# A change to a kernel

A Trainium2 kernel in raw Bass. Each change is traced through the code before it is run; then its result is given, and at the end why.

## The inputs

From the reference program:

~~~python
D_MODEL = 1024
BATCH = 1
SEQ = 1024
DEPTH = 1
CHUNK = 64
QUERY_BLOCK = 128
FOX_HEAD_DIM = 64
N_FOX_HEADS = (D_MODEL // 2) // FOX_HEAD_DIM
D_FOX = N_FOX_HEADS * FOX_HEAD_DIM
GDN_HEAD_DIM = 128
N_GDN_HEADS = (D_MODEL // 2) // GDN_HEAD_DIM
D_GDN = N_GDN_HEADS * GDN_HEAD_DIM
D_MIX = D_FOX + D_GDN
CONV_K = 4
D_FF = 4 * D_MODEL
EPS = 1e-6
PROJ_SIZES = (D_FOX, D_FOX, D_FOX, N_FOX_HEADS, D_GDN, D_GDN, D_GDN, N_GDN_HEADS, N_GDN_HEADS, D_GDN)
D_PROJ = sum(PROJ_SIZES)
kernel_name = "fox_gdn_hymba_sandwich_block"
_drawn_inputs = setup_inputs
def setup_inputs(seed: int = 0) -> dict:
    key = jax.random.key(seed)
    ks = jax.random.split(key, 16)
    f32 = jnp.float32
    def gain(k, n):
        return 1.0 + 0.1 * jax.random.normal(k, (n,), f32)
    x = jax.random.normal(ks[0], (BATCH, SEQ, D_MODEL), f32)
    pre_mix_norm = gain(ks[1], D_MODEL)
    w_in = jax.random.normal(ks[2], (D_MODEL, D_PROJ), f32) * D_MODEL ** -0.5
    fox_f_bias = 3.0 + 0.5 * jax.random.normal(ks[3], (N_FOX_HEADS,), f32)
    fox_out_norm = gain(ks[4], FOX_HEAD_DIM)
    gdn_conv_w = jax.random.normal(ks[5], (CONV_K, 3 * D_GDN), f32) * CONV_K ** -0.5
    gdn_a_log = jnp.log(jax.random.uniform(ks[6], (N_GDN_HEADS,), f32, 1.0, 16.0))
    dt = jnp.exp(jax.random.uniform(ks[7], (N_GDN_HEADS,), f32, np.log(1e-3), np.log(1e-1)))
    gdn_dt_bias = dt + jnp.log(-jnp.expm1(-dt))
    gdn_out_norm = gain(ks[8], GDN_HEAD_DIM)
    w_out = jax.random.normal(ks[9], (D_MIX, D_MODEL), f32) * D_MIX ** -0.5
    post_mix_norm = gain(ks[10], D_MODEL)
    pre_mlp_norm = gain(ks[11], D_MODEL)
    w_up = jax.random.normal(ks[12], (D_MODEL, D_FF), f32) * D_MODEL ** -0.5
    w_down = jax.random.normal(ks[13], (D_FF, D_MODEL), f32) * D_FF ** -0.5
    post_mlp_norm = gain(ks[14], D_MODEL)
    return {"x": x, "pre_mix_norm": pre_mix_norm, "w_in": w_in, "fox_f_bias": fox_f_bias,
            "fox_out_norm": fox_out_norm, "gdn_conv_w": gdn_conv_w, "gdn_a_log": gdn_a_log,
            "gdn_dt_bias": gdn_dt_bias, "gdn_out_norm": gdn_out_norm, "w_out": w_out,
            "post_mix_norm": post_mix_norm, "pre_mlp_norm": pre_mlp_norm, "w_up": w_up,
            "w_down": w_down, "post_mlp_norm": post_mlp_norm}
def setup_inputs(seed=0):
    import zlib
    import numpy as np
    out = dict(_drawn_inputs(seed))
    spreads = {}
    factors = {}
    for name, (base, spread) in spreads.items():
        noise = np.random.default_rng([zlib.crc32(name.encode()), seed]).standard_normal(out[name].shape)
        drawn = base * np.exp(spread * noise) if base else spread * noise
        out[name] = __import__('jax').numpy.asarray(drawn.astype(out[name].dtype))
    for name, factor in factors.items():
        out[name] = (out[name] * factor).astype(out[name].dtype)
    return out
~~~

## The kernel

This version passes the check below. Parts that the changes do not touch are left out, as marked.

~~~python
from contextlib import ExitStack
import itertools
import concourse.bass as bass
from concourse import mybir
F32 = mybir.dt.float32
F32R = mybir.dt.float32r
BF16 = mybir.dt.bfloat16
ALU = mybir.AluOpType
ACT = mybir.ActivationFunctionType
AX_X = mybir.AxisListType.X
P = 128
SEQ = 1024
D = 1024
KT = D // P
NT = SEQ // P
HALF = SEQ // 2
# ... lines 17 to 50 left out
HT = NT // 2
IDENT, DECAY_MASK, LEVEL_MASK = 0, 1, 2
N_CONST = 2 + LEVELS
def numbered(names):
    return {name: n + 1 for n, name in enumerate(names)}
# ... lines 56 to 75 left out
def list_prep(p):
# ... lines 77 to 102 left out
    for part in range(LANE_PARTS):
        to("dve", "lane", p, part)
# ... lines 105 to 227 left out
    before = [reader((p, w, g, l)) for w, l in {
        "X": [("TX", lev - 1)] * (lev > BASE), "TX": [("X", lev), ("XR", lev - 1)],
        "XR": [] if lev < BASE else [("TX", lev)] if lev < LEVELS - 1 else [("X", lev), ("XR", lev - 1)],
        "W": [("XR", LEVELS - 1), ("k", 0)], "U": [("XR", LEVELS - 1), ("v", 0)]}.get(what, [])]
    if what in ("fv", "z", "k", "q", "v"):
        before.append(("sp", "load", what, p))
    elif what in ("N", "A"):
        before += [("sp", "load", w, p) for w in ("k", "q")[:1 if what == "N" else 2]]
    elif (what, lev) in (("X", BASE), ("XR", BASE - 1)):
# ... lines 237 to 246 left out
        before = FOX_CHUNKS[max(FOX_CHUNK[(n, c)] - 1, 0)]
        return [("act", "exp", n)] + [(copied_by(*before), "copy") + before] * ((n, c) != (0, 0))
    if kind == "pv":
        before = [(copied_by(n, c), "copy", n, c), reader((FOX_TILES[n][0], "fv", 1, 0))]
# ... lines 251 to 253 left out
    before = [reader((n, w, c // HT, 0)) for w in "UA"] + [("pool", "qd", n), ("pool", "kd", (n, "k", 1, 0))]
# ... lines 255 to 265 left out
        before = norms_before("gdn", p - 2, 1) if what == "z" else last_state(p - 2) if what == "W" else []
# ... lines 267 to 302 left out
        before = [fill(*n)]
        if what == "v":
            before += [("pool", "power", (p, "k", g, 0))] + [fill(p - 1, "U", g, 0)] * (p >= 1)
        elif what in ("N", "A"):
# ... lines 307 to 317 left out
        before = FOX_TILES[n - 2][2] // 4
# ... lines 319 to 366 left out
    after, way = {key: [] for key in before}, {}
# ... lines 368 to 391 left out
    before = {key: follows(key) for key in keys}
# ... lines 393 to 407 left out
        for engine in ENGINES:
# ... lines 409 to 425 left out
def numbered_of(engine, *kinds):
    return numbered([item for item in ORDER[engine] if item[0] in kinds])
FILLS = [item[1] for item in ORDER["pe"] if item[0] == "fill"]
FILL = numbered(FILLS)
# ... lines 430 to 433 left out
TAIL = numbered(TAILS)
MEAN = numbered([item[1] for item in ORDER["dve"] if item[0] == "tail_mean"])
NORM_SUM = numbered_of("dve", "mean")
K_SCALE = numbered_of("dve", "scale")
FOX_RR = numbered([tail for tail in MEAN if tail[0] == "fox"])
NORMS = [item[1:] for item in ORDER["dve"] if item[0] == "tail_norm"]
NORM = numbered(NORMS)
# ... lines 441 to 445 left out
LATE_OUT = numbered(LATE_SCANS)
# ... lines 447 to 458 left out
IN_SPLIT_ORDER, IN_UP_ORDER = list(IN_BEFORE), list(IN_BEFORE)
# ... lines 460 to 462 left out
IN_UP, IN_SPLIT = numbered(IN_UP_ORDER), numbered(IN_SPLIT_ORDER)
def in_ring_of(f, i):
    if (f, i) in IN_BEFORE:
        return ("A", "X", "B", "A")[IN_BEFORE.index((f, i))]
# ... lines 467 to 482 left out
def in_c(f, what):
    return 5 * f + IN_C_ORDER.index(what) + 1
CONV_OPS = [(side, n, tap) for side in range(2) for n in range(2) for tap in range(1, TAPS)]
CONV_SHARE = ((0, 2), (2, 4), (4, 6), (6, 8), (8, 10), (10, 11), (11, 12))
def conv_count(f, done):
    return len(CONV_OPS) * CONV_PAIRS.index(f) + done
# ... lines 489 to 494 left out
def build(nc, x, pre_mix_norm, w_in, fox_f_bias, fox_out_norm, gdn_conv_w, gdn_a_log,
# ... lines 496 to 502 left out
    with ExitStack() as ctx:
# ... lines 504 to 510 left out
        HK = KT // 2
# ... lines 512 to 639 left out
        def tokens(n):
            return slice(HALO + n * HALF, HALO + (n + 1) * HALF)
# ... lines 642 to 744 left out
        I_S_ORDER = (5, 6, 7, 3)
        I_BT = numbered([(5, 0), (3, 0), (5, 1), (3, 1), (6, 0), (7, 0), (6, 1), (7, 1), (4, 2)])
        BT_PARTS = (slice(0, 3 * P), slice(3 * P, 4 * P), slice(0, 4 * P))
# ... lines 748 to 758 left out
        POST = numbered(POST_ORDER)
        def x_banks(t):
            return banks(6 if t % 2 == 0 else 2, 2)
        def i_bank(f, which):
            return banks(4 * (f % 2) + "abcd".index(which))
        def i_s_count(f, i):
            return 4 * f + I_S_ORDER.index(i) + 1
        def i_weights(f, i):
# ... lines 767 to 773 left out
            return i_s[:, I_S_ORDER.index(i), :, :]
# ... lines 775 to 808 left out
        h_raw = placed("h_raw", 77952, [P, KT, HALF])
        h_b22 = placed("h_b22", 94336, [P, HK, HALF])
        h_t1 = placed("h_t1", 102528, [P, HK, HALF])
# ... lines 812 to 824 left out
        bt_raw = {6: h_raw[:, 0:HK, :], 7: h_t3[:, :, :], 5: h_t1[:, :, :], 4: h_raw[:, HK:KT, :], 3: h_b22[:, :, :]}
# ... lines 826 to 830 left out
        s_w = placed("s_w", 135296, [P, 4, HK, P])
# ... lines 832 to 855 left out
        m_turned = sem("m_turned")
# ... lines 857 to 862 left out
        y_done = sem("y_done")
# ... lines 864 to 867 left out
        h2_raw_ready = sem("h2_raw_ready")
        h2_lo_ready = sem("h2_lo_ready")
        t1_ready = sem("t1_ready")
        t24_ready = sem("t24_ready")
        bt_hi_ready = sem("bt_hi_ready")
        bt_lo_ready = sem("bt_lo_ready")
        s_ready = sem("s_ready")
        u_hi_ready = sem("u_hi_ready")
        u_lo_ready = sem("u_lo_ready")
# ... lines 877 to 896 left out
            return banks(6, 2) if t == 1 else fox_s
        def out_banks(t):
            return banks(2 * (t % 2), 2)
        NPRE = 3
        BEFORE = [(0, 1), (1, 1), (0, 2), (1, 2), (2, 1), (2, 2)]
# ... lines 902 to 908 stand in the diff
        UP, SPLIT = numbered(UP_ORDER), numbered(SPLIT_ORDER)
        def ring_of(f, i):
            if (f, i) in BEFORE:
                return ("A", "X", "B")[BEFORE.index((f, i)) % 3]
            return {1: "A", 2: "B"}.get(i, i)
# ... lines 914 to 918 left out
        def splits_after(f, i):
            if f + 1 == FP:
                return ()
            count, target = SPLIT[(0, 3)], 0
            for g in range(f + 1):
                for j in up_turns(g):
                    count = max(count, target)
# ... lines 926 to 932 stand in the diff
            if f % 2 == 0 and not (first and f == 2):
                return f // 2 + 1
            return {1: 1, 2: 2}[f] if first else (f - 1) // 2 + 3
        def top_slot(f, first=False):
            return 1 if first and f == 2 else f % 2
        C_ORDER = ("u2", "u3", "c22", "c22r", "c21", "c21r", "c12", "c12r")
        def c_count(f, what):
# ... lines 940 to 948 stand in the diff
            if i == 1:
                return top[:, 0:HK, :]
            if i == 2:
                return top[:, HK:KT, :]
            if i == 4:
                return bot[:, HK:KT, :]
            return s_w[:, S_ORDER.index(i), :, :]
        def wait_up_weights(eng, f, i):
# ... lines 957 to 961 left out
            else:
                eng.wait_ge(s_ready, s_count(f, i))
# ... lines 964 to 975 left out
        def wd_wait(eng, quadrant, kf):
            j = [q == quadrant and a <= kf < b for q, a, b in WD_GROUPS].index(True)
# ... lines 978 to 996 left out
        def _(sp):
# ... lines 998 to 1050 left out
            def load_c(kind, h):
# ... lines 1052 to 1057 left out
                dst = c_raw[kind] if h else c_first[kind]
                sp.dma_start(dst[:, :], proj_dram[h, KIND_ROW["G" + kind.upper()], :, :]).then_inc(c_loaded[kind], 16)
# ... lines 1060 to 1139 left out
            def load_lanes(p):
                for g in range(2):
                    sp.wait_ge(dve_prep, DVE_PREP[("read", (p, "N", g, 0))])
                for b in range(NBLOCK):
                    rows = slice(BLOCK * b, BLOCK * (b + 1))
# ... lines 1145 to 1148 left out
            def store_lanes(p):
# ... lines 1150 to 1157 left out
                for b in range(NBLOCK):
                    rows = slice(BLOCK * b, BLOCK * (b + 1))
# ... lines 1160 to 1220 left out
            def load_pair(f):
                sp.wait_ge(s_ready, s_count(f - 2, 3))
# ... lines 1223 to 1225 left out
            def store_act(f, i):
# ... lines 1227 to 1233 left out
                else:
                    tile = s_act[i]
                    sp.wait_ge(act_sums, 4 * f + (7, 5, 6, 3).index(i) + 1)
# ... lines 1237 to 1262 left out
            sp.wait_ge(s_ready, 4 * FP)
# ... lines 1264 to 1270 left out
            for n in range(4, NSTEP):
# ... lines 1272 to 1279 left out
                if n == FP:
                    sp.wait_ge(s_ready, 4 * FP)
# ... lines 1282 to 1296 left out
        def _(act):
            def x_out(t):
                act.wait_ge(x_turned, t + 1)
                turned = x_banks(t).rearrange("p (k m) -> p k m", k=KT)
                if t < HT:
                    cols = slice(t * P, (t + 1) * P)
                    nc.scalar.activation(i_ba_hi[:, :, cols], turned, ACT.Copy).then_inc(x_hi, 1)
                    nc.scalar.activation(i_raw[:, :, cols], turned, ACT.Copy).then_inc(x_raw, 1)
                else:
                    cols = slice((t - HT) * P, (t - HT + 1) * P)
# ... lines 1307 to 1319 left out
            def bt_hi_part(i, part):
                cols = BT_PARTS[part]
                tiles = HT if part else HT - 1
                if i in (6, 4):
                    act.wait_ge(x_t24, 2 * tiles)
                elif i == 5:
                    act.wait_ge(x_t1, tiles)
                elif i == 7:
                    act.wait_ge(x_lo, HT + tiles)
                else:
                    act.wait_ge(x_raw, HT + tiles)
                if i == 7 and part == 0:
                    act.wait_ge(gate_w_lo_ready, 1)
                if i == 3 and part == 0:
                    act.wait_ge(x_normed, NT)
                nc.scalar.activation(i_bt_hi[i][:, :, cols], i_bt_raw[i][:, :, cols], ACT.Copy).then_inc(x_bt_hi, 1)
            def p1_out(f):
                after(act, f, 1)
                if f >= 3:
                    act.wait_ge(i_step, in_c(f - 3, "u2"))
                elif f == 2:
                    act.wait_ge(gate_dve, 4)
                    act.wait_ge(gate_act, 5)
                nc.scalar.activation(i_p1[f % 3][:, :], i_bank(f, "a"), ACT.Copy).then_inc(i_p1_copied, 1)
# ... lines 1344 to 1351 left out
            def c11_out(f):
                after(act, f, 2)
                side_free(f)
                nc.scalar.activation(o_top[f % 2][:, tokens(0)], i_bank(f, "a"), ACT.Copy).then_inc(i_c11_copied, 1)
# ... lines 1356 to 1382 left out
            for t in range(NT):
# ... lines 1384 to 1396 left out
                if t == 6:
                    i_hi(0, 2)
                    p1_out(0)
            x_out(NT - 2)
            i_hi(1, 2)
            p1_out(1)
            bt_hi_part(5, 0)
            bt_hi_part(3, 0)
            x_out(NT - 1)
            bt_hi_part(5, 1)
            bt_hi_part(3, 1)
            for part in range(2):
                for i in (6, 7):
                    bt_hi_part(i, part)
            i_hi(0, 6)
            i_hi(0, 7)
            c11_out(0)
            c11_out(1)
            bt_hi_part(4, 2)
# ... lines 1416 to 1472 left out
            def read(name):
                p, what, g, _ = name
                s, four = p % 2, slice(4 * g, 4 * g + 4)
# ... lines 1476 to 1481 left out
                dst = {"fv": v_tok[s][:, four, :], "z": z_tok[s][:, four, :],
# ... lines 1483 to 1494 left out
                nc.scalar.activation(dst, bank4(FILL[name] - 1), ACT.Copy).then_inc(act_prep, 1)
# ... lines 1496 to 1583 left out
            for f in range(NPAIR):
                for n, i in enumerate(in_turns(f)):
                    if i == 1:
                        p1_out(f)
                    elif i == 2:
                        c11_out(f)
# ... lines 1590 to 1614 left out
            def m_hi_part(t):
                act.wait_ge(m_turned, t + 1)
# ... lines 1617 to 1627 left out
            def h2_out(t):
                act.wait_ge(h2_turned, t + 1)
                if t < HT:
                    cols = slice(t * P, (t + 1) * P)
                    turned = banks(6, 2).rearrange("p (k m) -> p k m", k=KT)
                    nc.scalar.activation(ba_hi[:, :, cols], turned, ACT.Copy).then_inc(h2_hi_ready, 1)
                    nc.scalar.activation(h_raw[:, :, cols], turned, ACT.Copy).then_inc(h2_raw_ready, 1)
                else:
                    cols = slice((t - HT) * P, (t - HT + 1) * P)
                    nc.scalar.activation(h_b22[:, :, cols], banks(7).rearrange("p (k m) -> p k m", k=HK), ACT.Copy).then_inc(h2_raw_ready, 1)
            def up_hi(f, i):
                n, r = (f, i), ring_of(f, i)
                wait_up_weights(act, f, i)
                if RING_BEFORE[n] is not None:
                    act.wait_ge(up_done, UP[RING_BEFORE[n]])
                elif r == "A":
                    act.wait_ge(out_done, NT - 1)
                elif r in ("X", "B"):
                    act.wait_ge(out_done, NT)
                elif r == 6:
                    act.wait_ge(xn_stored[1], 16 * HT)
                    act.wait_ge(h2_normed, NT)
                elif r == 7:
                    act.wait_ge(h2_turned, NT)
                elif r == 5:
                    act.wait_ge(bt_lo_ready, BT[(6, 1)])
                else:
# ... lines 1655 to 1662 stand in the diff
                    act.wait_ge(t1_ready, tiles)
                elif i == 7:
                    act.wait_ge(h2_lo_ready, HT + tiles)
                else:
# ... lines 1667 to 1672 stand in the diff
            def p1_out(f):
                act.wait_ge(up_done, UP[(f, 1)])
                if f >= 3:
                    act.wait_ge(c_step, c_count(f - 3, "u2"))
                elif f == 2:
                    act.wait_ge(xn_stored[0], 16 * HT)
                    act.wait_ge(h2_normed, NT - 1)
                nc.scalar.activation(p1_buf[f % 3][:, :], first_bank(f), ACT.Copy).then_inc(p1_copied, 1)
            def c11_out(f):
                act.wait_ge(up_done, UP[(f, 2)])
                if f >= 3:
                    act.wait_ge(act_sums, 4 * (f - 3) + 3)
                    act.wait_ge(act_stored[(f - 3) % 2], 112 * ((f - 3) // 2 + 1))
                elif f == 0:
                    act.wait_ge(xn_stored[0], 16 * HT)
                else:
                    act.wait_ge(h2_turned, NT - 1)
                nc.scalar.activation(c11[f % 3][:, :], first_bank(f), ACT.Relu).then_inc(c11_relu, 1)
                act.wait_ge(c11_relu, f + 1)
                nc.scalar.activation(c11[f % 3][:, :], c11[f % 3][:, :], ACT.Square).then_inc(c11_ready, 1)
            m_hi_part(0)
            for t in range(NT - 1):
                m_hi_part(t + 1)
                out_square(t)
                if t >= 1:
# ... lines 1698 to 1703 stand in the diff
            up_hi(0, 2)
# ... lines 1705 to 1729 stand in the diff
                    if i == 1:
                        p1_out(f)
                    elif i == 2:
                        c11_out(f)
                    for g, j in splits_after(f, i):
                        up_hi(g, j)
            def d_hi(n):
                s = d_slot(n)
                act.wait_ge(raw_loaded[n % 4], 16 * (GDN_HEADS + n // 4 + 1))
                if n == 0:
                    act.wait_ge(u_lo_ready, SPLIT[(FP - 1, 4)])
                    act.wait_ge(s_ready, 4 * FP)
# ... lines 1742 to 1814 left out
        def _(dve):
            def x_out(t):
                turned = x_banks(t).rearrange("p (k m) -> p k m", k=KT)
                if t < HT:
                    cols = slice(t * P, (t + 1) * P)
                    dve.wait_ge(x_hi, t + 1)
                    dve.wait_ge(x_raw, t + 1)
                    nc.vector.tensor_tensor(i_ba_lo[:, :, cols], turned, i_ba_hi[:, :, cols].bitcast(F32), ALU.subtract).then_inc(x_lo, 1)
                else:
                    cols = slice((t - HT) * P, (t - HT + 1) * P)
                    dve.wait_ge(x_turned, t + 1)
                    nc.vector.tensor_tensor(i_t1[:, :, cols], turned[:, 0:HK, :], i_raw[:, 0:HK, cols], ALU.subtract).then_inc(x_t1, 1)
                    dve.wait_ge(x_raw, t + 1)
                    nc.vector.tensor_tensor(i_t3[:, :, cols], i_b22[:, :, cols], turned[:, 0:HK, :], ALU.subtract).then_inc(x_lo, 1)
            def i_lo(f, i):
                r = in_ring_of(f, i)
                dve.wait_ge(i_hi_ready, IN_SPLIT[(f, i)])
                nc.vector.tensor_tensor(i_ring_lo[r][:, :, :], i_weights(f, i), i_ring_hi[r][:, :, :].bitcast(F32), ALU.subtract).then_inc(i_lo_ready, 1)
            def bt_lo_part(i, part):
                cols = BT_PARTS[part]
                dve.wait_ge(x_bt_hi, I_BT[(i, part)])
                if i == 4:
                    dve.wait_ge(gate_done, 2)
                nc.vector.tensor_tensor(i_bt_lo[i][:, :, cols], i_bt_raw[i][:, :, cols], i_bt_hi[i][:, :, cols].bitcast(F32), ALU.subtract).then_inc(x_bt_lo, 1)
# ... lines 1839 to 1859 left out
            nc.vector.tensor_tensor(gate_w_lo[:, :, :], gate_w[:, :, :], gate_w_hi[:, :, :].bitcast(F32), ALU.subtract).then_inc(gate_w_lo_ready, 1)
            bt_lo_part(5, 0)
            bt_lo_part(3, 0)
            x_out(NT - 1)
            bt_lo_part(5, 1)
            bt_lo_part(3, 1)
            for part in range(2):
                for i in (6, 7):
                    bt_lo_part(i, part)
# ... lines 1869 to 1876 left out
            bt_lo_part(4, 2)
            log_rows = slice(ROW_CUM, ROW_BETA + GDN_HEADS)
            g_rows = slice(ROW_G, ROW_G + GDN_HEADS)
            r_rows = slice(ROW_REST, ROW_REST + GDN_HEADS)
            def gates(n):
                if n == 0:
                    dve.wait_ge(gate_act, 4)
                    dve.wait_ge(gate_read, 2)
                    nc.vector.scalar_tensor_tensor(out=gate_y[log_rows, :], in0=gate_y[log_rows, :], scalar=0.0, in1=gate_u[log_rows, :],
                                                   op0=ALU.min, op1=ALU.subtract, reverse1=True).then_inc(gate_dve, 1)
# ... lines 1887 to 1896 left out
                else:
                    dve.wait_ge(gate_dve, 4)
                    by_chunk = gate_rows[g_rows, :].rearrange("p (n c) -> p n c", c=CHUNK)
                    nc.vector.tensor_tensor(gate_rows[r_rows, :].rearrange("p (n c) -> p n c", c=CHUNK),
                                            by_chunk[:, :, CHUNK - 1:CHUNK].to_broadcast([GDN_HEADS, NCHUNK, CHUNK]), by_chunk,
                                            ALU.subtract).then_inc(gate_dve, 1)
            def gates_out(half):
                dve.wait_ge(gate_turned, 2 + half)
                cols = slice(half * HT, (half + 1) * HT)
                nc.vector.tensor_copy(gates_all[:, BETA, :, cols], turned_gates(ROW_BETA)).then_inc(gates_copied, 1)
                nc.vector.tensor_scalar(gates_all[:, MINUS_G, :, cols], turned_gates(ROW_G), -1.0, None, ALU.mult).then_inc(gates_copied, 1)
            def c_out(f, i):
                after(dve, f, i)
                if i == 6:
                    dve.wait_ge(i_p1_copied, f + 1)
                    if f >= 1:
                        dve.wait_ge(i_step, in_c(f - 1, "c12"))
                    nc.vector.tensor_tensor(i_u2[:, :], i_bank(f, "b"), i_p1[f % 3][:, :], ALU.add).then_inc(i_step, 1)
                    return
                if i == 7:
                    dve.wait_ge(i_step, in_c(f, "u2"))
                    nc.vector.tensor_tensor(i_u3[:, :], i_bank(f, "c"), i_u2[:, :], ALU.add).then_inc(i_step, 1)
                    return
                if i == 5:
                    if f >= 2 and pair_is_conv(f - 2):
                        dve.wait_ge(tap0_done, 2 * CONV_PAIRS.index(f - 2) + 2)
                        dve.wait_ge(conv_step, conv_count(f - 2, len(CONV_OPS)))
                    elif f >= 2:
                        dve.wait_ge(proj_stored[f % 2], stores_of(f - 2))
                    dve.wait_ge(i_step, in_c(f, "u3"))
                    nc.vector.tensor_tensor(o_bot[f % 2][:, tokens(1)], i_bank(f, "d"), i_u3[:, :], ALU.add).then_inc(i_step, 1)
                elif i == 4:
                    nc.vector.tensor_tensor(o_bot[f % 2][:, tokens(0)], i_bank(f, "c"), i_u2[:, :], ALU.add).then_inc(i_step, 1)
                elif i == 3:
                    nc.vector.tensor_tensor(o_top[f % 2][:, tokens(1)], i_bank(f, "d"), i_u2[:, :], ALU.add).then_inc(i_step, 1)
            def conv(f, a, b):
                for op in range(a, b):
                    s, n, tap = CONV_OPS[op]
                    if n == 0 and tap == 1:
                        dve.wait_ge(tap0_done, 2 * CONV_PAIRS.index(f) + s + 1)
                    dst = conv_y[s][:, n * HALF:(n + 1) * HALF]
                    if tap > 1:
                        dve.wait_ge(conv_step, conv_count(f, op))
                    nc.vector.scalar_tensor_tensor(out=dst, in0=side(f, s)[:, n * HALF + tap:(n + 1) * HALF + tap], scalar=conv_tap(f, s, tap),
                                                   in1=dst, op0=ALU.mult, op1=ALU.add).then_inc(conv_step, 1)
            def k_lo(n):
                dve.wait_ge(k_hi_ready, n + 1)
                lower = slice(FOX_DIM, 2 * FOX_DIM)
                nc.vector.tensor_tensor(k_parts(n)[lower, :], kk_raw[lower, :], k_parts(n)[lower, :].bitcast(F32), ALU.subtract).then_inc(k_lo_ready, 1)
# ... lines 1946 to 1958 left out
            def norm_scale(name):
                p, _, g, _ = name
                four = slice(4 * g, 4 * g + 4)
# ... lines 1962 to 1976 left out
            def lane(tile, offset, *dims):
                return bass.AP(tile[:, :].tensor, offset, [[tile.shape[1], LANES]] + [list(d) for d in dims])
            def lanes(p, part):
                done = LANE_OPS * p
                if part == 0:
# ... lines 1982 to 1998 left out
                elif part == 1:
# ... lines 2000 to 2012 left out
                elif part == 2:
# ... lines 2014 to 2024 left out
            def read(name):
                p, what, g, lev = name
                s, four = p % 2, slice(4 * g, 4 * g + 4)
# ... lines 2028 to 2072 left out
            def scan_v_new(h, c):
                dve.wait_ge(scan_v, h * (NCHUNK - 1) + c)
                nc.vector.tensor_tensor(v_new[:, :], u_all[h % 2][:, c, :], scan_ps[:, 0:P], ALU.subtract).then_inc(v_new_ready, 1)
# ... lines 2076 to 2085 left out
            def mean(tail):
                what, n, half = tail
                cols = slice(half * HT, (half + 1) * HT)
# ... lines 2089 to 2141 left out
            c_out(0, 6)
            i_lo(0, 4)
            c_out(0, 7)
            i_lo(0, 3)
            for f in range(NPAIR):
                for n, i in enumerate(in_turns(f)):
                    if i > 2 and (f, i) not in ((0, 6), (0, 7)):
                        c_out(f, i)
# ... lines 2150 to 2168 left out
            def m_lo_part(t):
                dve.wait_ge(m_hi_ready, t + 1)
                nc.vector.tensor_tensor(m_lo[t % 2][:, :, :], mixed_banks(t).rearrange("p (k m) -> p k m", k=KT), m_hi[t % 2][:, :, :].bitcast(F32),
                                        ALU.subtract).then_inc(m_lo_ready, 1)
            def h2_lo_part(t):
                dve.wait_ge(h2_raw_ready, t + 1)
                cols = slice(t * P, (t + 1) * P)
                nc.vector.tensor_tensor(ba_lo[:, :, cols], banks(6, 2).rearrange("p (k m) -> p k m", k=KT), ba_hi[:, :, cols].bitcast(F32),
                                        ALU.subtract).then_inc(h2_lo_ready, 1)
            def t1_part(t):
                cols = slice((t - HT) * P, (t - HT + 1) * P)
                dve.wait_ge(h2_turned, t + 1)
                nc.vector.tensor_tensor(h_t1[:, :, cols], banks(6).rearrange("p (k m) -> p k m", k=HK), h_raw[:, 0:HK, cols],
                                        ALU.subtract).then_inc(t1_ready, 1)
            def t3_part(t):
                cols = slice((t - HT) * P, (t - HT + 1) * P)
                dve.wait_ge(h2_raw_ready, t + 1)
                nc.vector.tensor_tensor(h_t3[:, :, cols], h_b22[:, :, cols], banks(6).rearrange("p (k m) -> p k m", k=HK),
                                        ALU.subtract).then_inc(h2_lo_ready, 1)
# ... lines 2188 to 2191 left out
            def out_norm(t):
# ... lines 2193 to 2195 left out
                nc.vector.scalar_tensor_tensor(out=y_buf[t % 2][:, :], in0=out_banks(t), scalar=o_rs[:, t:t + 1], in1=post_mix_row[:, :],
                                               op0=ALU.mult, op1=ALU.mult).then_inc(y_done, 1)
            def x_new_add(t):
                dve.wait_ge(row_loaded[t % 2], 16 * (GDN_HEADS + t // 2 + 1))
                dve.wait_ge(y_done, t + 1)
                nc.vector.tensor_tensor(x_t[t % 2][:, :], x_t[t % 2][:, :], y_buf[t % 2][:, :], ALU.add).then_inc(x_new_ready, 1)
            def h2_norm(t):
                dve.wait_ge(o_power, 2 * t + 2)
                nc.vector.scalar_tensor_tensor(out=y_buf[t % 2][:, :], in0=x_t[t % 2][:, :], scalar=o_rs[:, NT + t:NT + t + 1], in1=pre_mlp_row[:, :],
                                               op0=ALU.mult, op1=ALU.mult).then_inc(h2_normed, 1)
            def up_lo(f, i):
                r = ring_of(f, i)
# ... lines 2208 to 2214 stand in the diff
            for t in range(NT - 1):
                m_lo_part(t + 1)
                out_mean(t, 0)
                if 1 <= t <= HT:
                    h2_lo_part(t - 1)
                elif t > HT:
                    t1_part(t - 1)
                out_norm(t)
                if t > HT:
                    t3_part(t - 1)
# ... lines 2225 to 2253 stand in the diff
                dve.wait_ge(c_step, c_count(f, what) - 1)
                nc.vector.scalar_tensor_tensor(out=tile[:, :], in0=tile[:, :], scalar=0.0, in1=tile[:, :], op0=ALU.max, op1=ALU.mult).then_inc(c_step, 1)
            def c_out(f, i):
                dve.wait_ge(up_done, UP[(f, i)])
                if i == 6:
                    dve.wait_ge(p1_copied, f + 1)
                    psum_add(f, "u2", "b", p1_buf[f % 3][:, :], u2_buf[:, :])
                elif i == 7:
                    dve.wait_ge(c_step, c_count(f, "u2"))
                    psum_add(f, "u3", "c", u2_buf[:, :], u3_buf[:, :])
                elif i == 5:
# ... lines 2265 to 2270 stand in the diff
                elif i == 4:
                    psum_add(f, "c21", "c", u2_buf[:, :], c21[f % 2][:, :])
                    relu_square(f, "c21r", c21[f % 2])
                elif i == 3:
                    psum_add(f, "c12", "d", u2_buf[:, :], c12[f % 2][:, :])
                    relu_square(f, "c12r", c12[f % 2])
            def d_lo(n):
                s = d_slot(n)
                dve.wait_ge(d_hi_ready, 2 * n + 1)
# ... lines 2280 to 2290 stand in the diff
            def c22_block(m):
                dve.wait_ge(d_done, 5 * FP)
                dve.wait_ge(evac_act, E_BACK + m + 1)
                nc.vector.tensor_tensor(c_bot[:, m, HALF:D], banks(4 + m), c_bot[:, m, 0:HALF], ALU.add).then_inc(evac_dve, 1)
            def c21_block(m):
# ... lines 2296 to 2350 left out
        def _(pool):
# ... lines 2352 to 2361 left out
            def x_t24_part(t):
                cols = slice((t - HT) * P, (t - HT + 1) * P)
                pool.wait_ge(x_t1, t - HT + 1)
                pool.wait_ge(x_raw, t + 1)
                nc.gpsimd.tensor_tensor(i_raw[:, 0:HK, cols], i_b22[:, :, cols], i_t1[:, :, cols], ALU.subtract).then_inc(x_t24, 1)
                pool.wait_ge(x_t24, 2 * (t - HT) + 1)
                nc.gpsimd.tensor_tensor(i_raw[:, HK:KT, cols], i_raw[:, HK:KT, cols], i_raw[:, 0:HK, cols], ALU.subtract).then_inc(x_t24, 1)
            def s_part(f, i):
                top, bot = i_top[f % 2], i_bot[f % 2]
                a11, a12, a21, a22 = top[:, 0:HK, :], top[:, HK:KT, :], bot[:, 0:HK, :], bot[:, HK:KT, :]
                dst = i_s[:, I_S_ORDER.index(i), :, :]
                if f >= 1:
                    pool.wait_ge(i_lo_ready, IN_SPLIT[(f - 1, i)])
                if i == 5:
                    pool.wait_ge(top_loaded[f % 2], 16 * (f // 2 + 1))
                    pool.wait_ge(bot_loaded[f % 2], 16 * (f // 2 + 1))
                    nc.gpsimd.tensor_tensor(dst, a21, a22, ALU.add).then_inc(i_s_ready, 1)
                elif i == 6:
                    pool.wait_ge(i_s_ready, i_s_count(f, 5))
                    nc.gpsimd.tensor_tensor(dst, i_s[:, 0, :, :], a11, ALU.subtract).then_inc(i_s_ready, 1)
                elif i == 7:
                    nc.gpsimd.tensor_tensor(dst, a11, a21, ALU.subtract).then_inc(i_s_ready, 1)
                else:
                    pool.wait_ge(i_s_ready, i_s_count(f, 6))
                    nc.gpsimd.tensor_tensor(dst, a12, i_s[:, 1, :, :], ALU.subtract).then_inc(i_s_ready, 1)
# ... lines 2387 to 2394 left out
            s_part(0, 5)
            s_part(0, 6)
            x_t24_part(NT - 1)
            s_part(0, 7)
            s_part(0, 3)
            for i in I_S_ORDER:
                s_part(1, i)
# ... lines 2402 to 2406 left out
            for f in range(2, NPAIR):
                for i in I_S_ORDER:
                    s_part(f, i)
# ... lines 2410 to 2416 left out
            def k_decayed(name):
                p, _, g, _ = name
                four = slice(4 * g, 4 * g + 4)
# ... lines 2420 to 2434 left out
            def queries(i):
# ... lines 2436 to 2440 left out
                nc.gpsimd.tensor_tensor(q_lo[i % 2][:, :], src, q_hi[i % 2][:, :].bitcast(F32), ALU.subtract).then_inc(q_ready, 1)
            def power(tail):
                what, n, half = tail
                cols = slice(half * HT, (half + 1) * HT)
# ... lines 2445 to 2449 left out
            def w_lo_part(c):
                pool.wait_ge(w_out_hi, c + 1)
                nc.gpsimd.tensor_tensor(big_lo[:, :, c * P:(c + 1) * P], w_out_raw[c % 7][:, :, :], big_hi[:, :, c * P:(c + 1) * P].bitcast(F32),
                                        ALU.subtract).then_inc(w_out_lo, 1)
# ... lines 2454 to 2479 left out
                    w_lo_part(n)
            heads_over(pool)
            nc.gpsimd.memset(halves[:, :], -0.5).then_inc(cleared, 1)
            pool.wait_ge(cleared, 10)
            def power(n):
# ... lines 2485 to 2495 stand in the diff
                top, bot = w_top[f % 2], w_bot[f % 2]
                a11, a12, a21, a22 = top[:, 0:HK, :], top[:, HK:KT, :], bot[:, 0:HK, :], bot[:, HK:KT, :]
# ... lines 2498 to 2515 stand in the diff
                pool.wait_ge(c_step, c_count(f, "c12r"))
                if f >= 1:
                    pool.wait_ge(act_stored[(f - 1) % 2], 112 * ((f - 1) // 2 + 1))
                nc.gpsimd.tensor_tensor(s_act[7][:, :], a11, a21, ALU.subtract).then_inc(act_sums, 1)
                nc.gpsimd.tensor_tensor(s_act[5][:, :], a21, a22, ALU.add).then_inc(act_sums, 1)
                pool.wait_ge(act_sums, 4 * f + 2)
                nc.gpsimd.tensor_tensor(s_act[6][:, :], s_act[5][:, :], a11, ALU.subtract).then_inc(act_sums, 1)
                pool.wait_ge(act_sums, 4 * f + 3)
                nc.gpsimd.tensor_tensor(s_act[3][:, :], a12, s_act[6][:, :], ALU.subtract).then_inc(act_sums, 1)
# ... lines 2525 to 2538 stand in the diff
                if f + 2 < FP:
                    for i in S_ORDER:
                        s_part(f + 2, i)
                act_sum_part(f)
            def t_part(i, kf):
# ... lines 2544 to 2546 left out
                if i == 7:
                    wd_wait(pool, (1, 1), kf)
                    wd_wait(pool, (0, 1), kf)
                    nc.gpsimd.tensor_tensor(b12, b22, b12, ALU.subtract).then_inc(t_ready, 1)
# ... lines 2551 to 2554 left out
                elif i == 4:
                    pool.wait_ge(t_ready, t_count(6, kf))
                    pool.wait_ge(d_lo_ready, 2 * (FP + kf) + 2)
                    nc.gpsimd.tensor_tensor(b21, b21, b11, ALU.subtract).then_inc(t_ready, 1)
                else:
                    pool.wait_ge(d_lo_ready, 2 * (3 * FP + kf) + 2)
                    nc.gpsimd.tensor_tensor(b12, b22, b11, ALU.subtract).then_inc(t_ready, 1)
# ... lines 2562 to 2571 left out
        def _(pe):
# ... lines 2573 to 2627 left out
            def turn_gates(half):
# ... lines 2629 to 2635 left out
                for t in range(HT):
                    cols = slice((half * HT + t) * P, (half * HT + t + 1) * P)
# ... lines 2638 to 2666 left out
            def prep(name):
# ... lines 2668 to 2679 left out
                tok = [slice((4 * g + i) * P, (4 * g + i + 1) * P) for i in range(4)]
# ... lines 2681 to 2703 left out
                elif what == "X":
# ... lines 2705 to 2712 left out
                    else:
                        four_halves(f, slice(HB, P), lambda i: n_low[0:HB, g, i, HB:], lambda i: t_inv[0:HB, g, i, 0:HB])
# ... lines 2715 to 2724 left out
                elif what == "XR":
                    after_act("X", g, lev)
                    after_act("XR", g, lev - 1)
                    four_halves(f, slice(0, HB), lambda i: xb[HB:, g, i, 0:HB], lambda i: r_inv[HB:, g, i, HB:])
# ... lines 2729 to 2849 left out
            def turn_mixed(t):
# ... lines 2851 to 2861 left out
                last.then_inc(m_turned, 1)
# ... lines 2863 to 2870 left out
            for t in range(NT):
# ... lines 2872 to 2874 left out
                if t >= 2:
                    pe.wait_ge(y_done, t - 1)
                for n in range(2):
                    acc = banks(2 * (t % 2) + n)
                    cols = slice(n * HALF, (n + 1) * HALF)
# ... lines 2880 to 2886 left out
            def up(f, i):
# ... lines 2888 to 2898 left out
                if (f, i) == (0, 1):
                    pe.wait_ge(h2_lo_ready, HT)
                    pe.wait_ge(y_done, NT - 1)
# ... lines 2902 to 2909 left out
                elif f == 0:
                    pe.wait_ge(bt_lo_ready, BT[(i, 1)])
                    pe.wait_ge(y_done, NT)
                elif f == 1:
                    if i == 6:
                        pe.wait_ge(c11_relu, NPRE)
# ... lines 2916 to 2924 left out
                if f == 0 and i in (4, 3):
                    pe.wait_ge(bt_lo_ready, BT[(i, 1)])
                for k in range(HK):
                    nc.tensor.matmul(acc, ring_hi[r][:, k, :], b_hi[:, k, :], start=(first and k == 0), stop=False, skip_group_check=True)
                    nc.tensor.matmul(acc, ring_hi[r][:, k, :], b_lo[:, k, :], start=False, stop=False, skip_group_check=True)
# ... lines 2930 to 2936 stand in the diff
                s, acc = d_slot(n), d_bank(n // FP, m)
                cols = slice(m * P, (m + 1) * P)
                nc.tensor.matmul(acc, da_hi[s][:, cols], db_hi[s][:, :], start=start, stop=False, skip_group_check=True)
                nc.tensor.matmul(acc, da_hi[s][:, cols], db_lo[s][:, :], start=False, stop=False, skip_group_check=True)
                return nc.tensor.matmul(acc, da_lo[s][:, cols], db_hi[s][:, :], start=False, stop=stop, skip_group_check=True)
# ... lines 2942 to 2976 left out
def shape_constants():
    import numpy as np
    row, col = np.arange(P)[:, None], np.arange(P)[None, :]
    tiles = np.zeros((N_CONST + 1, P, P), np.float32)
    tiles[IDENT] = row == col
    same_chunk = row // CHUNK == col // CHUNK
    tiles[DECAY_MASK] = np.where(same_chunk & (col >= row), 0.0, -1e30)
    tiles[N_CONST] = np.where(col <= row, 0.0, -1e30)
    for lev in range(LEVELS):
        size = 2 ** lev
        tiles[LEVEL_MASK + lev] = (row // (2 * size) == col // (2 * size)) & (col // size % 2 == 1) & (row // size % 2 == 0)
    keep = np.ones((P, SEQ), np.float32)
    keep[ROW_G:ROW_G + 32, ::CHUNK] = 0.0
    return np.ascontiguousarray(tiles.transpose(1, 0, 2).reshape(P, (N_CONST + 1) * P)), keep
# ... lines 2991 to 3011 left out
~~~

## The check

Each version is built for the chip and then run in the instruction-level simulator with its race detector on. The run must end, and the outputs must be finite and agree with the reference within bounds. A version can fail by a data race, a semaphore race, a deadlock, NaN or inf, wrong values, a read of memory that it has not written, or a refusal by the build. The simulator fills memory that was never written with NaN and refuses most reads of bytes that still belong to an earlier tile.

## Change 1, to the kernel above

~~~diff
--- before.py
+++ after.py
@@ -902,7 +902,7 @@
         UP_ORDER = list(BEFORE)
         SPLIT_ORDER = list(BEFORE)
         def up_turns(f):
-            return (6, 7, 5, 4, 3) if f < NPRE else (1, 6, 7, 5, 2, 4, 3)
+            return (7, 6, 5, 4, 3) if f == 0 else (6, 7, 5, 4, 3) if f < NPRE else (1, 6, 7, 5, 2, 4, 3)
         for f in range(FP):
             SPLIT_ORDER += [(f, i) for i in up_turns(f)]
             UP_ORDER += [(f, i) for i in ((1, 6, 2, 7, 5, 4, 3) if f == FP - 1 else up_turns(f))]
@@ -926,7 +926,7 @@
                     target = SPLIT[(g + 1, j)] if (g + 1, j) not in BEFORE else 0
                     if (g, j) == (f, i):
                         return SPLIT_ORDER[count:max(count, target)]
-        S_ORDER = (5, 6, 7, 3)
+        S_ORDER = (7, 5, 6, 3)
         def s_count(f, i):
             return 4 * f + S_ORDER.index(i) + 1
         def top_count(f, first=False):
@@ -940,9 +940,8 @@
             return 8 * f + C_ORDER.index(what) + 1
         def c_bank(f, which):
             return banks(4 * (f % 2) + "abcd".index(which))
-        BT_ORDER = [(i, part) for part in range(2) for i in (6, 7, 5, 4, 3)]
-        BT = numbered(BT_ORDER)
-        BT_COLS = (slice(0, 3 * P), slice(3 * P, 4 * P))
+        BT_PIECES = {(6, 0): (0, 2), (7, 0): (0, 3), (7, 1): (3, 4), (6, 1): (2, 4), (5, 1): (0, 4), (4, 1): (0, 4), (3, 1): (0, 4)}
+        BT = numbered(list(BT_PIECES))
         def up_weights(f, i):
             first = (f, i) in BEFORE
             top, bot = w_top[top_slot(f, first)], w_bot[f % 2]
@@ -1655,8 +1654,8 @@
                     act.wait_ge(bt_lo_ready, BT[(4, 1)])
                 nc.scalar.activation(ring_hi[r][:, :, :], up_weights(f, i), ACT.Copy).then_inc(u_hi_ready, 1)
             def bt_hi_part(i, part):
-                cols = BT_COLS[part]
-                tiles = HT - 1 + part
+                begin, tiles = BT_PIECES[(i, part)]
+                cols = slice(begin * P, tiles * P)
                 if i in (6, 4):
                     act.wait_ge(t24_ready, 2 * tiles)
                 elif i == 5:
@@ -1667,6 +1666,8 @@
                     act.wait_ge(h2_raw_ready, HT + tiles)
                 if i != 6:
                     act.wait_ge(out_done, NT)
+                elif part == 0:
+                    act.wait_ge(m_turned, NT)
                 nc.scalar.activation(bt_hi[i][:, :, cols], bt_raw[i][:, :, cols], ACT.Copy).then_inc(bt_hi_ready, 1)
             def first_bank(f):
                 return banks((0, 4, 5)[f]) if f < NPRE else c_bank(f, "a")
@@ -1698,6 +1699,7 @@
                     h2_out(t - 1)
                 x_new_square(t)
             up_hi(0, 1)
+            bt_hi_part(6, 0)
             out_square(NT - 1)
             up_hi(1, 1)
             h2_out(NT - 2)
@@ -1705,25 +1707,24 @@
             p1_out(0)
             x_new_square(NT - 1)
             up_hi(1, 2)
-            bt_hi_part(6, 0)
+            bt_hi_part(7, 0)
             p1_out(1)
-            bt_hi_part(7, 0)
-            bt_hi_part(5, 0)
-            c11_out(0)
+            h2_out(NT - 1)
+            bt_hi_part(7, 1)
             up_hi(2, 1)
             up_hi(2, 2)
-            bt_hi_part(4, 0)
-            h2_out(NT - 1)
-            bt_hi_part(3, 0)
+            up_hi(0, 7)
+            bt_hi_part(6, 1)
+            c11_out(0)
+            up_hi(0, 6)
+            p1_out(2)
+            bt_hi_part(5, 1)
             c11_out(1)
-            p1_out(2)
-            for i in (6, 7, 5, 4, 3):
-                bt_hi_part(i, 1)
-            up_hi(0, 6)
-            up_hi(0, 7)
+            up_hi(0, 5)
+            bt_hi_part(4, 1)
+            up_hi(0, 4)
             c11_out(2)
-            up_hi(0, 5)
-            up_hi(0, 4)
+            bt_hi_part(3, 1)
             up_hi(0, 3)
             for f in range(FP):
                 for i in up_turns(f):
@@ -2208,7 +2209,8 @@
                 dve.wait_ge(u_hi_ready, SPLIT[(f, i)])
                 nc.vector.tensor_tensor(ring_lo[r][:, :, :], up_weights(f, i), ring_hi[r][:, :, :].bitcast(F32), ALU.subtract).then_inc(u_lo_ready, 1)
             def bt_lo_part(i, part):
-                cols = BT_COLS[part]
+                begin, end = BT_PIECES[(i, part)]
+                cols = slice(begin * P, end * P)
                 dve.wait_ge(bt_hi_ready, BT[(i, part)])
                 nc.vector.tensor_tensor(bt_lo[i][:, :, cols], bt_raw[i][:, :, cols], bt_hi[i][:, :, cols].bitcast(F32), ALU.subtract).then_inc(bt_lo_ready, 1)
             m_lo_part(0)
@@ -2225,29 +2227,40 @@
                 x_new_add(t)
                 out_mean(t, 1)
                 h2_norm(t)
+            def t24_last():
+                cols = slice((HT - 1) * P, HT * P)
+                dve.wait_ge(t24_ready, 2 * (HT - 1))
+                dve.wait_ge(t1_ready, HT)
+                dve.wait_ge(h2_raw_ready, NT)
+                nc.vector.tensor_tensor(h_raw[:, 0:HK, cols], h_b22[:, :, cols], h_t1[:, :, cols], ALU.subtract).then_inc(t24_ready, 1)
+                dve.wait_ge(t24_ready, 2 * HT - 1)
+                nc.vector.tensor_tensor(h_raw[:, HK:KT, cols], h_raw[:, HK:KT, cols], h_raw[:, 0:HK, cols], ALU.subtract).then_inc(t24_ready, 1)
             up_lo(0, 1)
+            bt_lo_part(6, 0)
             t1_part(NT - 2)
             out_mean(NT - 1, 0)
             up_lo(1, 1)
             out_norm(NT - 1)
             x_new_add(NT - 1)
+            up_lo(0, 2)
             t3_part(NT - 2)
-            up_lo(0, 2)
             out_mean(NT - 1, 1)
             up_lo(1, 2)
             h2_norm(NT - 1)
-            bt_lo_part(6, 0)
             bt_lo_part(7, 0)
+            t1_part(NT - 1)
+            t3_part(NT - 1)
+            t24_last()
             up_lo(2, 1)
             up_lo(2, 2)
-            bt_lo_part(5, 0)
-            t1_part(NT - 1)
-            t3_part(NT - 1)
-            bt_lo_part(4, 0)
-            bt_lo_part(3, 0)
-            for i in (6, 7, 5, 4, 3):
-                bt_lo_part(i, 1)
-                up_lo(0, i)
+            bt_lo_part(7, 1)
+            up_lo(0, 7)
+            bt_lo_part(6, 1)
+            up_lo(0, 6)
+            bt_lo_part(5, 1)
+            up_lo(0, 5)
+            bt_lo_part(4, 1)
+            up_lo(0, 4)
             def psum_add(f, what, bank, other, dst):
                 nc.vector.tensor_tensor(dst, c_bank(f, bank), other, ALU.add).then_inc(c_step, 1)
             def relu_square(f, what, tile):
@@ -2265,6 +2278,8 @@
                     if f >= 2:
                         dve.wait_ge(act_sums, 4 * (f - 2) + 4)
                         dve.wait_ge(act_stored[f % 2], 112 * (f // 2))
+                    elif f == 0:
+                        dve.wait_ge(bt_lo_ready, BT[(3, 1)])
                     dve.wait_ge(c_step, c_count(f, "u3"))
                     psum_add(f, "c22", "d", u3_buf[:, :], c22[f % 2][:, :])
                     relu_square(f, "c22r", c22[f % 2])
@@ -2280,11 +2295,15 @@
                 nc.vector.tensor_tensor(da_lo[s][:, :], a_raw[n % 4][:, :], da_hi[s][:, :].bitcast(F32), ALU.subtract).then_inc(d_lo_ready, 1)
                 dve.wait_ge(d_hi_ready, 2 * n + 2)
                 nc.vector.tensor_tensor(db_lo[s][:, :], d_moving(n), db_hi[s][:, :].bitcast(F32), ALU.subtract).then_inc(d_lo_ready, 1)
+            c_out(0, 6)
+            c_out(0, 7)
+            bt_lo_part(3, 1)
+            up_lo(0, 3)
             for f in range(FP):
                 for i in up_turns(f):
                     if (f, i) == (FP - 1, 3):
                         d_lo(0)
-                    if i > 2:
+                    if i > 2 and (f, i) not in ((0, 6), (0, 7)):
                         c_out(f, i)
                     for g, j in splits_after(f, i):
                         up_lo(g, j)
@@ -2485,11 +2504,13 @@
                 col = (n // 2 + NT * (n % 2)) if n < 2 * NT else n
                 pool.wait_ge(o_mean, n + 1)
                 nc.gpsimd.tensor_tensor(o_rs[:, col:col + 1], o_ms[:, col:col + 1], halves[:, 0:1], ALU.pow).then_inc(o_power, 1)
-            def t24_part(t):
+            def t2_part(t):
                 cols = slice((t - HT) * P, (t - HT + 1) * P)
                 pool.wait_ge(t1_ready, t - HT + 1)
                 pool.wait_ge(h2_raw_ready, t + 1)
                 nc.gpsimd.tensor_tensor(h_raw[:, 0:HK, cols], h_b22[:, :, cols], h_t1[:, :, cols], ALU.subtract).then_inc(t24_ready, 1)
+            def t4_part(t):
+                cols = slice((t - HT) * P, (t - HT + 1) * P)
                 pool.wait_ge(t24_ready, 2 * (t - HT) + 1)
                 nc.gpsimd.tensor_tensor(h_raw[:, HK:KT, cols], h_raw[:, HK:KT, cols], h_raw[:, 0:HK, cols], ALU.subtract).then_inc(t24_ready, 1)
             def s_part(f, i):
@@ -2498,18 +2519,18 @@
                 dst = s_w[:, S_ORDER.index(i), :, :]
                 if f >= 1:
                     pool.wait_ge(u_lo_ready, SPLIT[(f - 1, i)])
-                if i == 5:
+                if i == 7:
                     pool.wait_ge(top_loaded[f % 2], 16 * (NPAIR // 2 + top_count(f)))
                     pool.wait_ge(bot_loaded[f % 2], 16 * (NPAIR // 2 + f // 2 + 1))
+                    nc.gpsimd.tensor_tensor(dst, a11, a21, ALU.subtract).then_inc(s_ready, 1)
+                elif i == 5:
                     nc.gpsimd.tensor_tensor(dst, a21, a22, ALU.add).then_inc(s_ready, 1)
                 elif i == 6:
                     pool.wait_ge(s_ready, s_count(f, 5))
-                    nc.gpsimd.tensor_tensor(dst, s_w[:, 0, :, :], a11, ALU.subtract).then_inc(s_ready, 1)
-                elif i == 7:
-                    nc.gpsimd.tensor_tensor(dst, a11, a21, ALU.subtract).then_inc(s_ready, 1)
+                    nc.gpsimd.tensor_tensor(dst, s_w[:, S_ORDER.index(5), :, :], a11, ALU.subtract).then_inc(s_ready, 1)
                 else:
                     pool.wait_ge(s_ready, s_count(f, 6))
-                    nc.gpsimd.tensor_tensor(dst, a12, s_w[:, 1, :, :], ALU.subtract).then_inc(s_ready, 1)
+                    nc.gpsimd.tensor_tensor(dst, a12, s_w[:, S_ORDER.index(6), :, :], ALU.subtract).then_inc(s_ready, 1)
             def act_sum_part(f):
                 a11, a12, a21, a22 = c11[f % 3][:, :], c21[f % 2][:, :], c12[f % 2][:, :], c22[f % 2][:, :]
                 pool.wait_ge(c11_ready, f + 1)
@@ -2525,14 +2546,17 @@
             for t in range(NT):
                 power(2 * t)
                 if t > HT:
-                    t24_part(t - 1)
+                    t2_part(t - 1)
+                if HT < t < NT - 1:
+                    t4_part(t - 1)
                 power(2 * t + 1)
+            pool.wait_ge(y_done, NT)
+            s_part(0, 7)
+            t4_part(NT - 2)
+            s_part(0, 5)
             pool.wait_ge(h2_normed, NT)
-            for i in (5, 6):
-                s_part(0, i)
-            t24_part(NT - 1)
-            for i in (7, 3):
-                s_part(0, i)
+            s_part(0, 6)
+            s_part(0, 3)
             for i in S_ORDER:
                 s_part(1, i)
             for f in range(FP):
@@ -2930,7 +2954,7 @@
                     last = nc.tensor.matmul(acc, ring_lo[r][:, k, :], b_hi[:, k, :], start=False, stop=(k == HK - 1), skip_group_check=True)
                 last.then_inc(up_done, 1)
             for n, (f, i) in enumerate(UP_ORDER):
-                if n == 4:
+                if n == 3:
                     turn_h2(NT - 1)
                 up(f, i)
             def d_product(n, m, start, stop):
~~~

### Trace

1. Inventory in diff order.
 - `up_turns(0)` becomes (7,6,5,4,3), feeding UP, SPLIT and `splits_after`.
 - `S_ORDER` becomes (7,5,6,3): `s_w` slots and `s_ready` counts.
 - BT parts become `BT_PIECES`, seven entries.
 - `bt_hi_part` takes its columns from it, and (6,0) gains an `m_turned` wait.
 - ACT and DVE issue orders around the last tile change.
 - `t24_last` moves the last t2/t4 pair to DVE; Pool splits `t24_part` into `t2_part` and `t4_part`.
 - `c_out(0,5)` gains a wait on BT[(3,1)]; `c_out(0,6)` and `c_out(0,7)` move ahead of the loop.
 - `s_part` is reordered, its first two calls gated by `y_done`.
 - PE calls `turn_h2(NT - 1)` at n == 3.

2. Numbers. UP and SPLIT begin (0,1)1, (1,1)2, (0,2)3, (1,2)4, (2,1)5, (2,2)6, (0,7)7, (0,6)8, (0,5)9, (0,4)10, (0,3)11. ACT issues `up_hi` as 01, 11, 02, 12, 21, 22, 07, 06, 05, 04, 03. DVE issues `up_lo` in that order, with `up_lo(0, 3)` after the two early `c_out` calls. Both match SPLIT.

3. BT: (6,0)1, (7,0)2, (7,1)3, (6,1)4, (5,1)5, (4,1)6, (3,1)7. ACT issues 60, 70, 71, 61, 51, 41, 31; DVE the same. Every column is covered: 6 by 0:2 and 2:4, 7 by 0:3 and 3:4, the rest by 0:4. Waits: (6,0) needs `t24_ready` 4, (7,0) needs `h2_lo_ready` 7, (6,1) needs `t24_ready` 8, (5,1) needs `t1_ready` 4. Each matches its columns, so no unwritten column is read.

4. Can `t24_ready` be met by the wrong increments? Pool gives 1,2 (tile 4), 3,4 (tile 5), 5 (`t2_part(6)`), 6 (`t4_part(6)`). DVE waits `2 * (HT - 1)` = 6 before 7, then 7 before 8. The two engines' increments are strictly ordered.

5. Does `t24_last` read settled bytes? It waits `t1_ready` 4 and `h2_raw_ready` 8, so `h_t1` and `h_b22` of tile 7 are there. It overwrites `h_raw[:, 0:HK, 384:512]`, which `t1_part(7)` read; that read is covered by `t1_ready` 4. The second subtract waits for 7. All operands are SBUF fp32, legal on VectorE.

6. Loop through DVE, Pool and ACT at the tail. `bt_hi_part(6, 0)` needs t24 4, which Pool gives at t = 6 from `t1_part(5)` and `h2_out(5)`, both inside the loops. Pool at t = 7: `power(14)` needs `out_mean(7,0)`, `t2_part(6)` needs `t1_part(6)` and `h2_out(6)`, `power(15)` needs `out_mean(7,1)`. DVE reaches these using only 15 powers for `out_norm(7)`. `h2_norm(7)` needs power 16, which follows. Then `y_done` 8 is met, `s_part(0, 7)` runs, and `t4_part(6)` gives 6, releasing `t24_last`. The remaining condition is that the top and bottom loads of pair 0 do not wait on `up_lo(2, 2)`; the SP lines that decide this are left out.

7. PE: up(0,1), up(1,1), up(0,2), then `turn_h2(7)`. It needs `h2_normed` 8, which comes after `up_lo(1, 2)`, fed by `up_hi(1, 2)`. ACT issues that before `h2_out(7)`; ring A needs only `up_done` 1. up(0,2) needs `p1_out(0)`, also earlier on ACT. No cycle. Banks 6 and 7 were read by `h2_out(6)` and `t3_part(6)`, both ahead of `h2_norm(7)` in their queues. The first products use banks 0, 4 and 5, disjoint.

8. Later on ACT: `bt_hi_part(7, 1)` needs `h2_lo_ready` 8, from `t3_part(7)`, which needs `h2_out(7)`, earlier on ACT. `c11_out(0)` needs `up_done` 3; `p1_out(2)` needs 5, from up(2,1), whose `up_lo` DVE issues before `bt_lo_part(7, 1)`. `c11_out(2)` needs 6. `up_hi(0, 5)` needs BT 4 and `up_hi(0, 4)` needs BT 6, both earlier on DVE. DVE `c_out(0,6)` needs `up_done` 8, whose inputs are already issued; `c_out(0,7)` needs 7. `bt_lo_part(3, 1)` then follows, and up(0,3) waits for 7. Everything advances.

9. Did a lower BT threshold drop protection? Ring 5 waits BT[(6,1)]: formerly 6, now 4. Under both numberings all of 6 is done, and now all of 7 too. The ring 4/3 branch waits BT[(4,1)] = 6, which now covers all of 6, 7, 5 and 4; the old 9 covered those plus (3,0), never all of 3. Safe for any alias the old count fully protected.

10. `s_w`: slot 0 is i = 7, slot 1 i = 5, slot 2 i = 6, slot 3 i = 3. Reads use `S_ORDER.index(5)` and `index(6)`, as does `up_weights`. (0,7) and (0,5) now wait only for `y_done` 8, while slots 2 and 3 keep `h2_normed` 8. Is an older tenant of slots 0 and 1 still read? Slots 0-1 and 2-3 are 4096 B each, the size of a [P, D] fp32 row, and `y_done` marks the last read of `post_mix_row` while `h2_normed` marks `pre_mlp_row`. The split fits that layout, though the placement lines are left out.

11. Next pairs: `s_part(1, 7)` waits `up_lo` 7, (1,5) waits 9, (1,6) waits 8, (1,3) waits 11, all issued before any `up_lo(1, 6)`. `load_pair` waits on i = 3, still last. SPLIT goes pair by pair, so `s_part(f, 5)` waiting on (f-1,5) never depends on (f,6).

12. `splits_after(0, 7)`: count 11, target SPLIT[(1,7)] = 13, giving (1,6) and (1,7). For (0,6): count 13, target 12, giving an empty slice. ACT and DVE both walk `up_turns(0)`, so both agree. `up_hi(1, 6)` may wait for `up_done` 8, which PE reaches by itself.

13. `c_out(0, 6)` and `c_out(0, 7)` write `u2_buf` and `u3_buf` before `bt_hi_part(3, 1)` is known finished. c_step gives u2 = 1, u3 = 2, in order. The c22 write gains BT[(3,1)], covering the `h_b22` reads; c21 and c12 come later on DVE. If u2 or u3 shared `h_b22` there would be a race, but their placement is left out.

14. `bt_hi_part(6, 0)` now precedes `out_square(7)`, so `out_done` 8 is no longer implied. Its replacement wait is `m_turned` 8, and i = 6 was the one piece exempted from `out_done`. The ring swap of 7 before 6 keeps `h2_turned` 8 for ring 7 and `xn_stored[1]` plus `h2_normed` for ring 6. No printed line contradicts either.

15. Weighing: no printed fault is certain. The riskiest new access is the DVE write of `h_raw` tile 7, closed by `dve.wait_ge(t24_ready, 2 * (HT - 1))` with `t1_ready` and `h2_raw_ready`. The residual doubt is hidden aliasing of `bt_hi[6]`, `u2_buf` and `s_w`, which would show as a data race. The forecast is a pass.

Verdict before the run: it passes the check (chance of passing: 73 in 100).

### Result

The version passed the check. It also gave the right result on a Trainium2 chip.

## Why change 1 passed

A near version failed with a data race:

~~~text
RaceCondition: Single-core race (core 0)
READ(w_top1_245) without proper synchronization with prior op WRITE(w_top1_245) that updates top_loaded1 to 144, but this READ only waited on top_loaded1 >= 128. The prior op is SDMA packets on HWDGE queue of SP (qSPDynamicHW) engines 0,1,2,3,4,5,6,7,8,9,10,11,12,13,14,15 (#245 on engine 0).
Prior Instruction I-805 :  SP DMACopy wait:S[u_lo_ready]>=4 out=[dt.float32@w_top1_245_set:[[1024, 128], [128, 8], [1, 128]]] in=[dt.float32@in_w_up_dram_set+256:[[4096, 128], [524288, 8], [1, 128]]] queue=qSPDynamicHW mode=Copy oob_is_err=True cce_op=AluOpType.bypass single_packet=False ant_dge_precooked=True  update:S[top_loaded1]+=16
[cut]
~~~

From that version to this one:

~~~diff
--- before.py
+++ after.py
@@ -1711,8 +1711,8 @@
             p1_out(1)
             h2_out(NT - 1)
-            up_hi(0, 7)
             bt_hi_part(7, 1)
             up_hi(2, 1)
             up_hi(2, 2)
+            up_hi(0, 7)
             bt_hi_part(6, 1)
             c11_out(0)
@@ -2253,7 +2253,7 @@
             t24_last()
             up_lo(2, 1)
+            up_lo(2, 2)
             bt_lo_part(7, 1)
             up_lo(0, 7)
-            up_lo(2, 2)
             bt_lo_part(6, 1)
             up_lo(0, 6)
~~~

The place that could most easily break is the agreement between issue order and `SPLIT`. `up_lo` never waits for its weights: it waits `dve.wait_ge(u_hi_ready, SPLIT[(f, i)])` and relies on ACT having waited for the load before that increment. Counts mean the right split only if ACT issues in `SPLIT_ORDER`, which begins with `BEFORE`: (2,1) is 5, (2,2) is 6, (0,7) is 7. The rule comes from the code.

The passing version issues `up_hi(2, 1)`, `up_hi(2, 2)`, `up_hi(0, 7)`, and DVE follows suit. `top_slot` puts pair 2's early halves in slot 1, over pair 1's.

In the near version `up_hi(0, 7)` came fifth, so it supplied count 5. `up_lo(2, 1)` could then read `w_top1` when ACT had waited only for pair 1's load. The message fits: the write that raises `top_loaded1` to 144 is the load issued after `u_lo_ready` 4, the reader knew only 128, and `top_count(f, True)` gives 1 for pair 1 and 2 for pair 2, one load of 16 apart. The reader is likely `up_lo(2, 1)`, as the message does not name it. The DVE move in that version, `up_lo(0, 7)` before `up_lo(2, 2)`, likewise left `u_lo_ready` out of `SPLIT` order; no run isolates it.

The trace in hindsight. The forecast was right. Step 2 decided it: it numbered `SPLIT` and matched both queues to it, which is what the near version breaks.

Step 7 is false in "both ahead of h2_norm(7) in their queues": `h2_out(6)` is on ACT and `h2_norm(7)` on DVE. The order comes from `t3_part(6)`, earlier on DVE, which waits `h2_raw_ready` 7.

Steps 6, 10, 13 and 14 leaned on left-out lines: the pair 0 loads, the tenants of `s_w`, the placement of `u2_buf` and `u3_buf`, and what `m_turned` frees. The pass shows no hang or reported race from these in the simulator; the chip run shows a right result there, not the absence of a race.

To carry over. When splits are reordered and a semaphore is waited on by position in a list, number the increments on each queue and compare them with that list. A consumer that inherits its load wait through such a count can lose it when one item moves ahead.
